# Transformer blocks: forget-gated, memory, differential attention, convolution, gated FFN, expert routing

A Trainium2 kernel in Tile, and a series of changes to it. Each change is traced through the code, then its result is given.

The kernel runs 256 tokens through a chain of blocks and keeps the residual in the SBUF tile `h`. A `Stream` loads weights ahead and splits them into high and low parts, and in `gemm_col` and `gemm_row` `mm3` forms each product with them on TensorE from three matmuls into PSUM; the eight banks are single-slot tags `b0` to `b7`. In the first block `gemm_col` projects queries, keys, values and gates, and `soft_head` runs each head as three stages: logits with softmax, transpose, and product with the values. `pipeline` interleaves the stages of 16 heads while the generator `bg0`, advanced by `bg.pump`, issues the remaining projections between them. The framework inserts the semaphores from the traced order of reads and writes, so the place of each pump in the code fixes which write precedes which read.

## The inputs

The reference program's inputs, by name, type and shape:

~~~text
x: float32 [1, 256, 1024]
mem: float32 [1, 256, 1024]
norm_mix: float32 [2, 1024]
norm_mem: float32 [2, 1024]
norm_ffn: float32 [2, 1024]
w_mem_kv: float32 [2, 1024, 512]
g_mq: float32 [2, 64]
g_mk: float32 [2, 64]
fox_w_in: float32 [1, 1024, 2572]
fox_b_f: float32 [1, 12]
fox_g_q: float32 [1, 64]
fox_g_k: float32 [1, 64]
fox_w_out: float32 [1, 1024, 1024]
conv_w_in: float32 [1, 1024, 1792]
conv_b_in: float32 [1, 1536]
conv_dw: float32 [1, 31, 768]
conv_dw_b: float32 [1, 768]
conv_ln_g: float32 [1, 768]
conv_ln_b: float32 [1, 768]
conv_w_out: float32 [1, 1024, 1024]
ffn_w_gate: float32 [1, 1024, 2816]
ffn_w_up: float32 [1, 1024, 2816]
ffn_w_down: float32 [1, 2816, 1024]
moe_router: float32 [1, 1024, 8]
moe_w_gate: float32 [1, 8, 1024, 3584]
moe_w_up: float32 [1, 8, 1024, 3584]
moe_w_down: float32 [1, 8, 3584, 1024]
c_2: float32 [1, 1024]
ada_w_2: float32 [1, 1024, 6144]
ada_b_2: float32 [1, 6144]
mix_norm_g_2: float32 [1, 1024]
w_in_2: float32 [1, 1024, 3072]
lambda_q1_2: float32 [1, 64]
lambda_k1_2: float32 [1, 64]
lambda_q2_2: float32 [1, 64]
lambda_k2_2: float32 [1, 64]
diff_subln_g_2: float32 [1, 128]
w_out_2: float32 [1, 1024, 1024]
ffn_norm_g_2: float32 [1, 1024]
w_ff1_2: float32 [1, 1024, 4096]
w_ff2_2: float32 [1, 4096, 1024]
final_norm_g_2: float32 [1024]
~~~

## The kernel

This version passes the check below. Parts that the changes do not touch are left out, as marked.

~~~python
import math
from contextlib import ExitStack
import numpy as np
import concourse.bass as bass
import concourse.tile as tile
from concourse import mybir
from concourse._compat import with_exitstack
F32 = mybir.dt.float32
F32R = mybir.dt.float32r
BF = mybir.dt.bfloat16
I32 = mybir.dt.int32
U32 = mybir.dt.uint32
AF = mybir.ActivationFunctionType
OP = mybir.AluOpType
AX = mybir.AxisListType
PSUM = bass.MemoryType.PSUM
DRAM = bass.MemoryType.DRAM
D = 1024
KD = 8
T = 256
EPS = 1e-6
NEG = -1e30
FFN_W = 2816
EXP_W = 3584
FF2_W = 4096
NE = 8
NB, NC = 3, 4
PT = (11, 12, 12, 12, 13, 20)
MQ_AT = 2
class Ring:
    def __init__(self, slots):
        self.slots = list(slots)
    def alloc(self, shape, dtype, name):
# ... lines 34 to 36 left out
        return pool.tile(shape, dtype, name=name, tag=tag, bufs=1)
    def add(self, slots):
        self.slots = list(slots) + self.slots
    def drop(self, pool):
        self.slots = [s for s in self.slots if s[0] is not pool]
class Spec:
    def __init__(self, parts, a, b, na):
        self.parts, self.a, self.b, self.na = parts, a, b, na
class Stream:
    def __init__(self, nc, specs, raw, hi, lo, ahead):
        self.nc, self.specs = nc, specs
        self.raw, self.hi, self.lo, self.ahead = raw, hi, lo, ahead
# ... lines 49 to 89 left out
    def run_ahead(self, n=None):
        lim = min(self.ndone + (self.ahead if n is None else n), len(self.units))
        while self.npr < lim and all(self.owner.get(r.slots[0], -1) < self.ndone for r in (self.hi, self.lo)):
            self.prep()
# ... lines 94 to 99 left out
    def grow(self, pool, n):
        self.hi.add([(pool, f"h{i}") for i in range(n)])
        self.lo.add([(pool, f"l{i}") for i in range(n)])
# ... lines 103 to 108 left out
    def done(self, n):
        self.ndone += n
        self.run_ahead()
def two_blocks(tc, A, out):
    nc = tc.nc
    top = ExitStack()
    const = top.enter_context(tc.tile_pool(name="const", bufs=1))
    keep = top.enter_context(tc.tile_pool(name="keep", bufs=1))
    ringA = top.enter_context(tc.tile_pool(name="ringA", bufs=1))
    hlA = top.enter_context(tc.tile_pool(name="hlA", bufs=1))
    psp = top.enter_context(tc.tile_pool(name="psp", bufs=1, space=PSUM))
    dram = top.enter_context(tc.tile_pool(name="dram", bufs=1, space=DRAM))
    top.enter_context(tc.manual_schedule())
    def bank(i, shape=(128, 512)):
        return psp.tile(list(shape), F32, name=f"b{i}", tag=f"b{i}", bufs=1)
    V, S, G, PE = nc.vector, nc.scalar, nc.gpsimd, nc.tensor
    def col(w, c0, n):
        v = w.rearrange("(k p) n -> p k n", p=128)
        if n == 512:
            return [Spec([(v[:, k:k + 4, c0:c0 + n], 0, n)], 4, n, 2) for k in (0, 4)]
        if n == 256:
            return [Spec([(v[:, :, c0:c0 + n], 0, n)], 8, n, 4)]
        return [Spec([(v[:, k:k + 4, c0:c0 + n], 0, n)], 4, n, 2) for k in (0, 4)]
    def rows(w, r0, n):
        return [Spec([(w[r:r + 256, :].rearrange("(c p) n -> p c n", p=128), 0, D)], 2, D, 1)
                for r in range(r0, r0 + n, 256)]
    def blocks(n):
        return [(c, min(512, n - c)) for c in range(0, n, 512)]
    specs = []
    fw = A["fox_w_in"][0]
    for c0, n in ((2304, 268), (0, 512), (512, 512), (1024, 512), (1536, 512)):
        specs += col(fw, c0, n)
    specs += col(A["w_mem_kv"][0], 0, 512) + col(fw, 2048, 256)
    specs += rows(A["fox_w_out"][0], 0, D)
    def ffn_blocks(width):
        b = blocks(width)
        return b[-1:] + b[:-1] if b[-1][1] < 512 else b
    def ffn_specs(gs, down, width):
        r, prev = [], None
        for c0, n in ffn_blocks(width):
            for g in gs:
                r += col(g, c0, n)
            if prev is not None:
                r += rows(down, *prev)
            prev = (c0, n)
        return r + rows(down, *prev)
    specs += ffn_specs((A["ffn_w_gate"][0], A["ffn_w_up"][0]), A["ffn_w_down"][0], FFN_W)
    cw = A["conv_w_in"][0]
    cv = cw.rearrange("(k p) n -> p k n", p=128)
    specs += col(A["w_mem_kv"][1], 0, 512)
    for c in range(6):
        if c == MQ_AT:
            specs += col(cw, 1536, 256)
        specs.append(Spec([(cv[:, :, c * 128:c * 128 + 128], 0, 128),
                           (cv[:, :, 768 + c * 128:768 + c * 128 + 128], 128, 256)], 8, 256, 4))
# ... lines 164 to 180 left out
    W = Stream(nc, specs, raw, Ring([(hlA, f"h{i}") for i in range(5)]),
               Ring([(hlA, f"l{i}") for i in range(5)]), 4)
    x_in = A["x"][0].rearrange("(b p) d -> b p d", p=128)
    h = keep.tile([128, 2, D], F32, name="h")
    growp = top.enter_context(tc.tile_pool(name="grow", bufs=2))
    def pool(es, name, bufs, side=None):
        return es.enter_context(tc.tile_pool(name=name, bufs=bufs, side=side, reuse_waits="tile"))
    def grow_load(ap, eng=None):
        g = growp.tile([128, D], F32, name="grow")
        (eng or nc.sync).dma_start(g, ap[None, :].to_broadcast([128, D]))
        return g
# ... lines 192 to 196 left out
    jp = const.tile([128, 128], I32, name="jp")
    G.iota(jp, pattern=[[1, 128]], base=0, channel_multiplier=-1)
    ident = const.tile([128, 128], F32, name="ident")
    V.tensor_scalar(ident, jp, 0.0, None, op0=OP.is_equal)
    identb = const.tile([128, 128], BF, name="identb")
    V.tensor_scalar(identb, jp, 0.0, None, op0=OP.is_equal)
    causal = const.tile([128, 128], BF, name="causal")
    V.tensor_scalar(causal, jp, 0.0, NEG, op0=OP.is_gt, op1=OP.mult)
    utri = const.tile([128, 128], F32, name="utri")
    V.tensor_scalar(utri, jp, 0.0, None, op0=OP.is_ge)
    ones = const.tile([128, 128], F32, name="ones")
    V.memset(ones, 1.0)
    mhalf = const.tile([128, 16], F32, name="mhalf")
    G.memset(mhalf, -0.5)
    onec = ones[:, 0:1]
    bfx = const.tile([128, 12], F32, name="bfx")
    nc.sync.dma_start(bfx, A["fox_b_f"][0][None, :].to_broadcast([128, 12]))
    NR = 108
    prm = const.tile([NR, 128], F32, name="prm")
    G.memset(prm, 1.0)
    R = {}
# ... lines 218 to 238 left out
    P = const.tile([128, NR], F32, name="P")
    gsc = const.tile([128, 4], F32, name="gsc")
    dwc = const.tile([128, 6, 31], F32, name="dwc")
    def param_columns():
        b = bank(7)
        PE.transpose(b[:, 0:NR], prm, ident[0:NR, 0:NR])
        S.activation(P, b[:, 0:NR], AF.Copy)
        V.memset(gsc, 1.0)
        V.tensor_scalar(gsc[0:64, 0:1], P[0:64, R["fgq"]:R["fgq"] + 1], 0.125, None, op0=OP.mult)
        for i in range(2):
            V.tensor_scalar(gsc[0:64, 1 + i:2 + i], P[0:64, R[f"gmq{i}"]:R[f"gmq{i}"] + 1], 0.125,
                            None, op0=OP.mult)
    def pc(name, j=0, n=128):
        return P[0:n, R[name] + j:R[name] + j + 1]
    work = top.enter_context(tc.tile_pool(name="work", bufs=2))
    def rstd(ss, n, m):
        v = work.tile([128, 16], F32, name="var", bufs=4)
        V.tensor_scalar(v[:, 0:n], ss, 1.0 / m, EPS, op0=OP.mult, op1=OP.add)
        r = work.tile([128, 16], F32, name="rst", bufs=4)
        G.tensor_tensor(r[:, 0:n], v[:, 0:n], mhalf[:, 0:n], op=OP.pow)
        return r[:, 0:n]
    def row_norm(src, dst, grow=None):
        ss = work.tile([128, 1], F32, name="ss", bufs=4)
# ... lines 262 to 267 left out
    def split(src, hi_, lo_):
        S.activation(hi_, src, AF.Copy)
        V.tensor_tensor(lo_, src, hi_.bitcast(F32), op=OP.subtract)
    def turn(src, n, th, tl, k0, tb, banks):
        for g in range(0, n, 4):
            m = min(4, n - g)
            b = bank(banks[(g // 4) % len(banks)])
            for j in range(m):
                PE.transpose(b[:, j * 128:j * 128 + 128], src[:, (g + j) * 128:(g + j) * 128 + 128], ident)
            v = b.rearrange("p (j t) -> p j t", t=128)[:, 0:m]
            sl = slice(tb * 128, tb * 128 + 128)
            split(v, th[:, k0 + g:k0 + g + m, sl], tl[:, k0 + g:k0 + g + m, sl])
    def mm3(o, xh, xl, wh, wl, first, last):
        PE.matmul(o, xh, wh, start=first, stop=False)
        PE.matmul(o, xl, wh, start=False, stop=False)
        PE.matmul(o, xh, wl, start=False, stop=last)
    def gemm_col(o, xt, n, tbs=(0, 1), outer=False):
        th, tl = xt
        nu = 8 // (4 if n == 256 else 2)
        na = 8 // nu
        def one(u, i, tb):
            wh, wl = u
            for kk in range(na):
                k = i * na + kk
                mm3(o[tb], th[:, k, tb * 128:tb * 128 + 128], tl[:, k, tb * 128:tb * 128 + 128],
                    wh[:, kk, :], wl[:, kk, :], k == 0, k == 7)
        if outer:
            us = W.take(nu)
            for tb in tbs:
                for i, u in enumerate(us):
                    one(u, i, tb)
                    if tb == tbs[-1]:
                        W.done(1)
                    yield
        else:
            for i in range(nu):
                u = W.take(1)[0]
                for tb in tbs:
                    one(u, i, tb)
                    if tb == tbs[-1]:
                        W.done(1)
                    yield
    def gemm_row(o, ht, chunks, first, last, outer=False, tbs=(0, 1)):
        th, tl = ht
        nch = len(chunks)
        def one(u, i, tb):
            wh, wl = u
            c = chunks[i]
            for n in range(2):
                mm3(o[tb][n], th[:, c, tb * 128:tb * 128 + 128], tl[:, c, tb * 128:tb * 128 + 128],
                    wh[:, 0, n * 512:n * 512 + 512], wl[:, 0, n * 512:n * 512 + 512],
                    first and i == 0, last and i == nch - 1)
        if outer:
            us = W.take(nch)
            for tb in tbs:
                for i, u in enumerate(us):
                    one(u, i, tb)
                    if tb == tbs[-1]:
                        W.done(1)
                    yield
        else:
            for i in range(nch):
                u = W.take(1)[0]
                for tb in tbs:
                    one(u, i, tb)
                    if tb == tbs[-1]:
                        W.done(1)
                    yield
    def run(g):
        for _ in g:
            pass
    class Bg:
        def __init__(self, g=None):
            self.g = g
        def pump(self, n=1):
            for _ in range(n):
                if self.g is None:
                    return
                try:
                    next(self.g)
                except StopIteration:
                    self.g = None
# ... lines 350 to 352 left out
    scr = top.enter_context(tc.tile_pool(name="scr", bufs=2))
    lv = ExitStack()
    xtp = [pool(lv, "xtp", 2)]
    def new_xt():
        return (xtp[0].tile([128, 8, T], F32R, name="xth"), xtp[0].tile([128, 8, T], F32R, name="xtl"))
    def norm_only(src, grow, xn=None):
        if xn is None:
            xn = scr.tile([128, D], F32, name="xn")
        row_norm(src, xn, grow)
        return xn
    def norm_turn(src, grow, xt, tb, banks):
        turn(norm_only(src, grow), 8, xt[0], xt[1], 0, tb, banks)
    def heads_stats(pss, nh):
        ss = work.tile([128, 16], F32, name="ssh")
        for i, ps in enumerate(pss):
            sq = work.tile([128, 512], F32, name="sq")
            S.activation(sq[:, 0:nh * 64], ps, AF.Square)
            V.reduce_sum(ss[:, i * nh:i * nh + nh], sq[:, 0:nh * 64].rearrange("p (h d) -> p h d", d=64),
                         axis=AX.X)
        return rstd(ss[:, 0:len(pss) * nh], len(pss) * nh, 64)
    def heads_apply(ps, r, nh, dst):
        V.tensor_tensor(dst, ps.rearrange("p (h d) -> p h d", d=64),
                        r[:, :, None].to_broadcast([128, nh, 64]), op=OP.mult)
    def run_with(g, hooks):
        i = 0
        for _ in g:
            i += 1
            if i in hooks:
                hooks[i]()
# ... lines 382 to 386 left out
    def soft_head(ap, qT, kT, vv, kd, hq, causal_mask, Lb, O, oc, vcol, rinv, ri, vw=64,
                  copy=None):
        n0 = 128 if causal_mask is not None else 256
        L = bank(Lb)
        PE.matmul(L[:, 0:n0], qT[0:kd, hq, 0:128], kT[0:kd, hq, 0:n0], start=True,
                  stop=causal_mask is None)
        if causal_mask is not None:
            PE.matmul(L[:, 0:128], identb, causal_mask, start=False, stop=True)
        PE.matmul(L[:, n0:n0 + 256], qT[0:kd, hq, 128:256], kT[0:kd, hq, 0:256], start=True,
                  stop=causal_mask is None)
        if causal_mask is not None:
            PE.matmul(L[:, n0 + 128:n0 + 256], identb, causal_mask, start=False, stop=True)
        cell = {}
        def stats():
            mx = work.tile([128, 2], F32, name="mx", bufs=3)
            V.reduce_max(mx[:, 0:1], L[:, 0:n0], axis=AX.X, negate=True)
            V.reduce_max(mx[:, 1:2], L[:, n0:n0 + 256], axis=AX.X, negate=True)
            p = cell["p"] = ap.tile([128, 512], F32, name="p", bufs=3)
            S.activation(p[:, 0:n0], L[:, 0:n0], AF.Exp, bias=mx[:, 0:1], accum_out=rinv[:, 0, ri:ri + 1])
            S.activation(p[:, n0:n0 + 256], L[:, n0:n0 + 256], AF.Exp, bias=mx[:, 1:2],
                         accum_out=rinv[:, 1, ri:ri + 1])
            return second
        def second():
            nb = n0 // 128 + 2
            b = L
            for j in range(nb):
                PE.transpose(b[:, j * 128:j * 128 + 128], cell["p"][:, j * 128:j * 128 + 128], ident)
            pT = ap.tile([128, 512], F32, name="pT")
            (copy or V.tensor_copy)(pT[:, 0:nb * 128], b[:, 0:nb * 128])
            def third():
                n = n0 // 128
                for tb, js in ((0, range(n)), (1, range(n, n + 2))):
                    js = list(js)
                    for i, j in enumerate(js):
                        PE.matmul((O() if callable(O) else O)[tb][:, oc:oc + vw], pT[:, j * 128:j * 128 + 128],
                                  vv[:, j - js[0], vcol:vcol + vw], start=i == 0, stop=i == len(js) - 1)
            return third
        return stats
    def o_norm(ap, O, rinv, h0, nh, tb, w=64):
        n = nh * w
        V.reciprocal(rinv[:, tb, h0:h0 + nh], rinv[:, tb, h0:h0 + nh])
        o = ap.tile([128, 512], F32, name="on")
        V.tensor_tensor(o[:, 0:n].rearrange("p (h d) -> p h d", d=w),
                        O[tb][:, 0:n].rearrange("p (h d) -> p h d", d=w),
                        rinv[:, tb, h0:h0 + nh, None].to_broadcast([128, nh, w]), op=OP.mult)
        return o
    def mem_load(i, m):
        g = grow_load(A["norm_mem"][i])
        for tb in range(2):
            nc.sync.dma_start(m[:, tb], A["mem"][0, tb * 128:tb * 128 + 128])
        return g, [m[:, 0], m[:, 1]]
    def mem_norm(gr):
        r = []
        for m in gr[1]:
            ss = work.tile([128, 1], F32, name="ss", bufs=4)
            x = scr.tile([128, D], F32, name="xn")
            S.activation(x, m, AF.Square, accum_out=ss)
            r.append(rstd(ss, 1, D))
        for m, q in zip(gr[1], r):
            V.scalar_tensor_tensor(m, m, q, gr[0], op0=OP.mult, op1=OP.mult)
        return gr[1]
    def mem_kv(i, o, mkT, mv, ap, Tb):
        r = heads_stats([o[tb][:, 0:256] for tb in range(2)], 4)
        for tb in range(2):
            S.activation(mv[:, tb], o[tb][:, 256:512], AF.Copy)
        def apply():
            kn = [ap.tile([128, 4, 64], F32, name="kn") for tb in range(2)]
            for tb in range(2):
                heads_apply(o[tb][:, 0:256], r[:, 4 * tb:4 * tb + 4], 4, kn[tb])
            def fin():
                for tb in range(2):
                    heads_turn(kn[tb], 64, 4, pc(f"gmk{i}", n=64), mkT, tb, bank(Tb[tb]))
            return fin
        return apply
    def mq_heads(i, o, mqT, ap, Tb):
        r = heads_stats(o, 4)
        def apply():
            qn = [ap.tile([128, 4, 64], F32, name="kn") for tb in range(2)]
            for tb in range(2):
                heads_apply(o[tb], r[:, 4 * tb:4 * tb + 4], 4, qn[tb])
            def fin():
                for tb in range(2):
                    heads_turn(qn[tb], 64, 4, gsc[0:64, 1 + i:2 + i], mqT, tb, bank(Tb[tb]))
            return fin
        return apply
    def pipeline(jobs, lag, after={}):
        q2, q3 = [], []
        n = len(jobs)
        for i in range(n + lag + 1):
            if 0 <= i - lag < n:
                q3.append(q2.pop(0)())
            if 0 <= i - lag - 1 < n:
                q3.pop(0)()
                if i - lag - 1 in after:
                    after[i - lag - 1]()
            if i < n:
                st = jobs[i]()
                yield
                q2.append(st())
            else:
                yield
            yield
    po = ExitStack()
    op_ = pool(po, "atto", 2)
    ph = ExitStack()
    ap = pool(ph, "att", 2)
    a1 = pool(ph, "att1", 1)
    u0 = new_xt()
    mld = mem_load(0, a1.tile([128, 2, D], F32, name="memn"))
    xn0 = norm_only(h[:, 0], gmix0)
    W.run_ahead(2)
    turn(xn0, 8, u0[0], u0[1], 0, 0, [0, 1])
    xn1 = norm_only(h[:, 1], gmix0)
    qT = a1.tile([66, 12, T], F32, name="qT")
    kT = a1.tile([66, 12, T], F32, name="kT")
    vN = a1.tile([128, 2, 768], F32, name="vN")
    mqT = a1.tile([64, 4, T], F32, name="mqT")
    mkT = a1.tile([64, 4, T], F32, name="mkT")
    mv = a1.tile([128, 2, 256], F32, name="mv")
    dwr = [ap.tile([128, 512], F32, name="p", bufs=3) for i in range(2)]
    for i in range(2):
        nc.sync.dma_start(dwr[i][0:31, 0:384], A["conv_dw"][0, :, i * 384:i * 384 + 384])
    cs = a1.tile([128, 2, 12], F32, name="cs")
    ncs = a1.tile([128, 2, 12], F32, name="ncs")
    rinv = op_.tile([128, 2, 16], F32, name="rinv", bufs=1)
    lf = a1.tile([128, 2, 12], F32, name="lf")
    lt = a1.tile([128, 2, 12], F32, name="lt")
    o = [bank(4), bank(5)]
    g = gemm_col([o[0][:, 0:268], o[1][:, 0:268]], u0, 268, outer=True)
    for i in range(4):
        next(g)
    turn(xn1, 8, u0[0], u0[1], 0, 1, [2, 3])
    run(g)
    for tb in range(2):
        V.tensor_tensor(lf[:, tb], o[tb][:, 0:12], bfx, op=OP.add)
    st_ = {}
    st_["mq"] = mq_heads(0, [o[tb][:, 12:268] for tb in range(2)], mqT, ap, (6, 7))
    V.scalar_tensor_tensor(lt, lf, -1.0, lf, op0=OP.mult, op1=OP.max)
    S.activation(lt, lt, AF.Exp, scale=-1.0)
    S.activation(lt, lt, AF.Ln, bias=onec)
    def forget():
        V.scalar_tensor_tensor(lf, lf, 0.0, lt, op0=OP.min, op1=OP.subtract)
        st_["mq"] = st_["mq"]()
    def columns():
        param_columns()
        b = bank(6)
        for c in range(6):
            PE.transpose(b[:, c * 32:c * 32 + 31], dwr[c // 3][0:31, c % 3 * 128:c % 3 * 128 + 128],
                         ident[0:31, 0:31])
        S.activation(dwc, b[:, 0:192].rearrange("p (c w) -> p c w", w=32)[:, :, 0:31], AF.Copy)
    def cumulate():
        cb = bank(7)
        PE.matmul(cb[:, 0:12], utri, lf[:, 0], start=True, stop=True)
        PE.matmul(cb[:, 12:24], ones, lf[:, 0], start=True, stop=False)
        PE.matmul(cb[:, 12:24], utri, lf[:, 1], start=False, stop=True)
        V.tensor_copy(cs, cb[:, 0:24].rearrange("p (b h) -> p b h", b=2))
        V.tensor_scalar(ncs, cs, -1.0, None, op0=OP.mult)
    o = [bank(2), bank(3)]
    run_with(gemm_col(o, u0, 512), {2: forget, 7: cumulate})
    def qk_block(o, qh, kh):
        nh = qh[1] + kh[1]
        r = heads_stats(o, 8)
        qas = []
        for tb in range(2):
            qa = ap.tile([128, 8, 66], F32, name="qa")
            G.memset(qa[:, :, 64:66], 1.0)
            if qh[1]:
                G.tensor_copy(qa[:, 0:qh[1], 65], cs[:, tb, qh[0]:qh[0] + qh[1]])
            if kh[1]:
                G.tensor_copy(qa[:, qh[1]:nh, 64], ncs[:, tb, kh[0]:kh[0] + kh[1]])
            qas.append(qa)
        def apply():
            for tb in range(2):
                heads_apply(o[tb], r[:, 8 * tb:8 * tb + 8], 8, qas[tb][:, :, 0:64])
        def fin(bks=(6, 7)):
            for tb in range(2):
                qa = qas[tb]
                for g in range(0, nh, 4):
                    b = bank(bks[(g // 4) % 2])
                    if g < qh[1]:
                        heads_turn(qa[:, g:g + 4], 66, 4, gsc[0:66, 0:1], qT[:, qh[0] + g:qh[0] + g + 4], tb, b)
                    else:
                        heads_turn(qa[:, g:g + 4], 66, 4, P[0:66, R["fgk"]:R["fgk"] + 1],
                                   kT[:, kh[0] + g - qh[1]:kh[0] + g - qh[1] + 4], tb, b)
        return apply, fin
    ap_, fin = qk_block(o, (0, 8), (0, 0))
    o = [bank(0), bank(1)]
    run_with(gemm_col(o, u0, 512), {1: columns, 3: lambda: st_["mq"](), 4: ap_, 8: fin})
    ap_, fin = qk_block(o, (8, 4), (0, 4))
    mx_ = mem_norm(mld)
    mT = new_xt()
    o = [bank(2), bank(3)]
    def turn_mem0(tb):
        turn(mx_[tb], 8, mT[0], mT[1], 0, tb, [4, 5])
    run_with(gemm_col(o, u0, 512), {4: ap_, 6: lambda: turn_mem0(0), 8: fin})
    ap_, fin = qk_block(o, (0, 0), (4, 8))
    OO = {}
    oT = []
    acc0 = [[], []]
    def bg0():
        ov, om = [bank(0), bank(1)], [bank(6), bank(7)]
        yield from gemm_col(ov, u0, 512)
        g = gemm_col(om, mT, 512)
        next(g)
        yield
        for tb in range(2):
            S.activation(vN[:, tb, 0:512], ov[tb], AF.Copy)
        yield from g
        ob = [bank(0), bank(1)]
        ov = [ob[0][:, 0:256], ob[1][:, 0:256]]
        g = gemm_col(ov, u0, 256)
        next(g)
        yield
        f = mem_kv(0, om, mkT, mv, ap, (6, 7))
        next(g)
        yield
        next(g)
        f = f()
        yield
        run(g)
        yield
        for tb in range(2):
            S.activation(vN[:, tb, 512:768], ov[tb], AF.Copy)
        f()
        while not oT:
            yield
        acc0[0] += [bank(0), bank(1)]
        acc0[1] += [bank(6), bank(7)]
        yield from gemm_row(acc0, oT[0], [0, 1, 2, 3], True, False, outer=True)
    bg = Bg(bg0())
    bg.pump(3)
    turn_mem0(1)
    ap_()
    bg.pump(3)
    def O_of(half):
        if half not in OO:
            OO[half] = [bank(4), bank(5)]
        return OO[half]
    def fox_job(i):
        return lambda: soft_head(ap, qT, kT, vN, 66, i, causal, 2 + i % 2, lambda: O_of(i // 8), (i % 8) * 64,
                                 i * 64, rinv, i)
    def mem_job(i):
        return lambda: soft_head(ap, mqT, mkT, mv, 64, i, None, 2 + i % 2, lambda: O_of(1), (4 + i) * 64,
                                 i * 64, rinv, 12 + i)
    jobs = [fox_job(i) for i in range(12)] + [mem_job(i) for i in range(4)]
    j1 = jobs[1]
    def with_turns():
        x = j1()
        fin((4, 5))
        return x
    jobs[1] = with_turns
    on = {}
    def half0():
        for tb in range(2):
            on[tb] = o_norm(op_, OO[0], rinv, 0, 8, tb)
    def half0_turn():
        oT.append(new_xt())
        for tb in range(2):
            turn(on[tb], 4, oT[0][0], oT[0][1], 0, tb, [6 + tb])
    for i, _ in enumerate(pipeline(jobs, 1, {7: half0, 8: half0_turn})):
        if i % 2 == 0 or i // 2 % 5 in (0, 1, 3):
            bg.pump(1)
    oT = oT[0]
    for tb in range(2):
        on[tb] = o_norm(op_, OO[1], rinv, 8, 8, tb)
    bg.finish()
    def residual(acc, tb):
        for n in range(2):
            V.tensor_tensor(h[:, tb, n * 512:n * 512 + 512], h[:, tb, n * 512:n * 512 + 512],
                            acc[tb][n], op=OP.add)
    def out_proj(xt, order, add, norm, turned, acc, bks, more=0):
        es = ExitStack()
        if more:
            hlB = pool(es, "hlB", 1, "right")
            W.grow(hlB, more)
        g = gemm_row(acc, xt, order, False, True, outer=True)
        for i in range(len(order)):
            next(g)
        if more:
            W.shrink(hlB)
        add(acc, 0)
        x0 = norm(0)
        for i in range(min(5, len(order))):
            next(g)
        turned(x0, 0, bks[0:2])
        run(g)
        if more:
            W.clear_of(hlB)
        es.close()
        add(acc, 1)
        x1 = norm(1)
        return lambda: turned(x1, 1, bks[2:4])
    ph.close()
    z0 = new_xt()
    gffn0 = grow_load(A["norm_ffn"][0])
    for tb in range(2):
        turn(on[tb], 4, oT[0], oT[1], 4, tb, [2 + tb])
    t1 = out_proj(oT, [4, 5, 6, 7], residual, lambda tb: norm_only(h[:, tb], gffn0),
                  lambda x, tb, bk: turn(x, 8, z0[0], z0[1], 0, tb, bk), acc0, (2, 3, 4, 5))
    po.close()
    def ffn(xt, width, gated, t1, finish, tick=lambda: None, free=lambda b: None, near_end=lambda: None):
        with ExitStack() as es:
            fp = pool(es, "ffn", 2)
            acc = [[bank(4), bank(5)], [bank(6), bank(7)]]
            prev = None
            rot = 0
            bl = ffn_blocks(width)
            def ticked(g):
                for _ in g:
                    tick()
            for fi, (c0, n) in enumerate(bl):
                gv = [bank(rot)[:, 0:n], bank(rot + 1)[:, 0:n]]
                g = gemm_col(gv, xt, n, outer=fi == 0)
                if fi == 0:
                    for i in range(2 if n == 256 else 4):
                        next(g)
                    t1()
                ticked(g)
                hn = [fp.tile([128, 512], F32, name=f"sg{tb}") for tb in range(2)]
                for tb in range(2):
                    S.activation(hn[tb][:, 0:n], gv[tb], AF.Silu if gated else AF.Relu)
                if gated:
                    r2 = (rot + 2) % 4
                    gv = [bank(r2)[:, 0:n], bank(r2 + 1)[:, 0:n]]
                    ticked(gemm_col(gv, xt, n))
                for tb in range(2):
                    V.tensor_tensor(hn[tb][:, 0:n], gv[tb], hn[tb][:, 0:n], op=OP.mult)
                free(rot if gated else 2)
                if prev is not None:
                    ticked(gemm_row(acc, prev[0], list(range(prev[1] // 128)), prev[2], False))
                ht = (fp.tile([128, 4, T], F32R, name="hth"), fp.tile([128, 4, T], F32R, name="htl"))
                for tb in range(2):
                    turn(hn[tb], n // 128, ht[0], ht[1], 0, tb, [(rot if gated else 2) + tb])
                prev = (ht, n, fi == 0)
                rot = (rot + 2) % 4 if gated else 0
            near_end()
            g = gemm_row(acc, prev[0], list(range(prev[1] // 128)), False, True, outer=True)
            for i in range(prev[1] // 128):
                next(g)
            finish(acc, 0)
            run(g)
            finish(acc, 1)
    colsA = const.tile([128, 48], F32, name="colsA")
    ad = ExitStack()
    adp = pool(ad, "ada", 2)
    cs2 = adp.tile([128, 8], F32, name="cs2", bufs=1)
# ... lines 733 to 736 left out
    def ada_load(i):
        if i < 24:
            t = adp.tile([128, 4, 512], F32, name="adw")
            nc.sync.dma_start(t, av[:, (i % 2) * 4:(i % 2) * 4 + 4, (i // 2) * 512:(i // 2) * 512 + 512])
            ada_t[i] = t
    def ada():
        for j in range(12):
            m = adp.tile([128, 512], F32, name="adm", bufs=3)
# ... lines 745 to 766 left out
    gd = dram.tile([16, 128], F32, name="gd")
# ... lines 768 to 777 left out
    def adtick():
# ... lines 779 to 782 left out
        if adg.g is None and "ld" not in m1_:
            m1_["ld"] = mem_load(1, adp.tile([128, 4, 512], F32, name="adw").rearrange(
                "p a (b n) -> p (a b n)", b=1).rearrange("p (t d) -> p t d", t=2))
    def adfree(bk):
        ada_sum(bk)
        left[0] -= 1
        if left[0] == 0:
            adg.finish()
            ada_sum(bk)
            V.tensor_tensor(colsA, colsA, P[:, R["adab"]:R["adab"] + 48], op=OP.add)
            adtick()
            m1_["x"] = mem_norm(m1_["ld"])
            gr = adp.tile([8, 2, 128], F32, name="gr", bufs=1)
            b = bank(bk)
            for i in range(2):
                PE.transpose(b[0:8, i * 128:i * 128 + 128], colsA[:, 16 + 24 * i:24 + 24 * i], ident)
            S.activation(gr, b[0:8, 0:256].rearrange("p (a b) -> p a b", a=2), AF.Copy)
            for i in range(2):
                nc.sync.dma_start(gd[8 * i:8 * i + 8], gr[:, i])
    def turn_mem():
        nonlocal gmix1
        m1_["t"] = new_xt()
        for tb in range(2):
            turn(m1_["x"][tb], 8, m1_["t"][0], m1_["t"][1], 0, tb, [2 * tb, 2 * tb + 1])
        gmix1 = grow_load(A["norm_mix"][1])
    ffn(z0, FFN_W, True, t1, fin0, adtick, adfree, turn_mem)
    ad.close()
    ph = ExitStack()
    cp = pool(ph, "conv", 1)
    ap = pool(ph, "att2", 2)
    mkT = cp.tile([64, 4, T], F32, name="mkT")
    mqT = cp.tile([64, 4, T], F32, name="mqT")
    mv = cp.tile([128, 2, 256], F32, name="mv")
    rinv = cp.tile([128, 2, 4], F32, name="rinv")
    om = [bank(4), bank(5)]
    run_with(gemm_col(om, m1_["t"], 512), {3: lambda: turn(xs[0], 8, u1[0], u1[1], 0, 0, [2, 3])})
    turn(xs[1], 8, u1[0], u1[1], 0, 1, [2, 3])
    uT = cp.tile([128, 6, 30 + T], F32, name="uT")
    G.memset(uT[:, :, 0:30], 0.0)
    vT = cp.tile([128, 6, T], F32, name="vT")
    diag = {}
    tapb = bank(3)
    def diagonals(c):
        diag[c] = []
        for w in range(PT[c]):
            d = ap.tile([128, 128], F32, name="dh", bufs=33)
            S.activation(d, ident, AF.Copy, scale=dwc[:, c, w:w + 1])
            diag[c].append(d)
            yield
    def pe_taps(c):
# ... lines 833 to 838 left out
    def dve_taps(c):
        v2 = ap.tile([128, T], F32, name="v2")
# ... lines 841 to 853 left out
    O = [ob4[:, 0:256], ob4[:, 256:512]]
# ... lines 855 to 859 left out
    def conv_in(c, tick):
# ... lines 861 to 874 left out
        sg = ap.tile([128, T], F32, name="sg")
        S.activation(sg, b[:, T:2 * T], AF.Sigmoid, bias=pc("bin", 6 + c))
        V.scalar_tensor_tensor(uT[:, c, 30:30 + T], b[:, 0:T], pc("bin", c), sg, op0=OP.add, op1=OP.mult)
    def tap_end(c, b):
        V.tensor_tensor(vT[:, c], vT[:, c], b[:, c % 2 * T:c % 2 * T + T], op=OP.add)
# ... lines 880 to 942 left out
    dg = cp.tile([128, T], F32, name="dg")
# ... lines 944 to 952 left out
    ph.close()
    rb = ExitStack()
    m1 = pool(rb, "moe1", 1, "right")
    ringB = pool(rb, "ringB", 1, "right")
    zN = m1.tile([128, 2, D], F32, name="zN")
    W.raw.add([(ringB, f"r{i}") for i in range(NB)])
# ... lines 959 to 962 left out
    wr = m1.tile([128, 8, 8], F32, name="wr")
    nc.gpsimd.dma_start(wr, A["moe_router"][0].rearrange("(k p) e -> p k e", p=128))
    wrh = m1.tile([128, 8, 8], F32R, name="wrh")
    wrl = m1.tile([128, 8, 8], F32R, name="wrl")
    split(wr, wrh, wrl)
    iota = m1.tile([128, 256], F32, name="iota")
    G.iota(iota, pattern=[[1, 256]], base=0, channel_multiplier=0, allow_small_or_imprecise_dtypes=True)
    ustr = m1.tile([128, 128], F32, name="ustr")
    V.tensor_scalar(ustr, jp, 0.0, None, op0=OP.is_gt)
    out_proj(mix, [0, 1, 2, 3, 4, 5], residual, lambda tb: norm_only(h[:, tb], gffn1, zN[:, tb]),
             lambda x, tb, bk: turn(x, 8, zT[0], zT[1], 0, tb, bk), accc, (0, 1, 2, 3), 3)()
    lg = m1.tile([128, 2, 8], F32, name="lg")
    sel = m1.tile([128, 2, 8], F32, name="sel")
    gate = m1.tile([128, 2, 8], F32, name="gate")
    place = m1.tile([128, 2, 8], F32, name="place")
    mxi = m1.tile([128, 2, 8], U32, name="mxi")
    mxv = m1.tile([128, 2, 8], F32, name="mxv")
    mxf = m1.tile([128, 2, 8], F32, name="mxf")
    gg = m1.tile([128, 2, 4], F32, name="gg")
    oh2 = m1.tile([128, 2, 8], F32, name="oh2")
# ... lines 983 to 1019 left out
    def gather(e, base):
        xe = (mp.tile([128, 8, 128], F32R, name="xeh"), mp.tile([128, 8, 128], F32R, name="xel"))
        p = mp.tile([128, 2, 128], F32, name="oneh")
# ... lines 1023 to 1035 left out
        pt = mp.tile([128, 256], F32, name="ptok")
        S.activation(pt, b[:, 0:256], AF.Copy)
        return xe, pt
    def combine(e, acc, pt):
        y = scr.tile([128, D], F32, name="xn")
# ... lines 1041 to 1050 left out
    def overflow():
        cnt = m1.tile([128, 8], F32, name="cnt")
# ... lines 1053 to 1055 left out
        mxc = m1.tile([128, 1], F32, name="mxc")
        V.tensor_copy(cnt, b[:, 0:8])
        V.reduce_max(mxc, cnt, axis=AX.X)
        mci = m1.tile([128, 1], I32, name="mci")
# ... lines 1060 to 1062 left out
        def wt2():
            return scr.tile([128, 2, 512], F32, name="xn")
        with tc.If(most > 128):
            for e in range(NE):
                xe, pt = gather(e, 128)
                acc = [bank(4), bank(5)]
                for fi, (c0, n) in enumerate(blocks(EXP_W)):
# ... lines 1070 to 1081 left out
                    sg = mp.tile([128, 512], F32, name="sg")
                    S.activation(sg, gu[0], AF.Silu)
                    V.tensor_tensor(sg, gu[1], sg, op=OP.mult)
                    ht = (mp.tile([128, 4, 128], F32R, name="hth"), mp.tile([128, 4, 128], F32R, name="htl"))
# ... lines 1086 to 1100 left out
    for e in range(NE):
        xe = xes[e][0]
        for fi, (c0, n) in enumerate(bl):
# ... lines 1104 to 1106 left out
            sg = mp.tile([128, 512], F32, name="sg")
            S.activation(sg, gb, AF.Silu)
            run(gemm_col([ub], xe, n, tbs=(0,)))
            V.tensor_tensor(sg, ub, sg, op=OP.mult)
            if prev is not None:
                pe_, pacc, pht, pfi = prev
                run(gemm_row([pacc], pht, list(range(4)), pfi == 0, pfi == len(bl) - 1, tbs=(0,)))
                if pfi == len(bl) - 1:
                    combine(pe_, pacc, xes.pop(pe_)[1])
            if fi == 0:
                acc = [bank(4), bank(5)]
            ht = (mp.tile([128, 4, 128], F32R, name="hth"), mp.tile([128, 4, 128], F32R, name="htl"))
            turn(sg, 4, ht[0], ht[1], 0, 0, [rot])
            prev = (e, acc, ht, fi)
            if fi == 4 and e + 1 < NE:
                xes[e + 1] = gather(e + 1, 0)
    pe_, pacc, pht, pfi = prev
    run(gemm_row([pacc], pht, list(range(4)), False, True, tbs=(0,)))
    combine(pe_, pacc, xes.pop(pe_)[1])
    mo.close()
    rb.close()
    xtp[0] = pool(lv, "xtp2", 2)
    gcol = const.tile([128, 16], F32, name="gcol")
    for i, nm in enumerate(("mixg", "ffng")):
        V.scalar_tensor_tensor(gcol[:, 8 * i:8 * i + 8], colsA[:, 8 + 24 * i:16 + 24 * i], 1.0,
                               P[:, R[nm]:R[nm] + 8], op0=OP.add, op1=OP.mult)
    def mod_norm(tb):
        xn = scr.tile([128, D], F32, name="xn")
        row_norm(h[:, tb], xn)
        return xn
    def mod_turn(i, xn, xt, tb, banks):
        sl = slice(tb * 128, tb * 128 + 128)
        for g in range(2):
            b = bank(banks[g])
            for j in range(4):
                PE.transpose(b[:, j * 128:j * 128 + 128], xn[:, (g * 4 + j) * 128:(g * 4 + j) * 128 + 128], ident)
            y = work.tile([128, 512], F32, name="sq")
            for j in range(4):
                k = g * 4 + j
                S.activation(y[:, j * 128:j * 128 + 128], b[:, j * 128:j * 128 + 128], AF.Identity,
                             scale=gcol[:, 8 * i + k:8 * i + k + 1], bias=colsA[:, 24 * i + k:24 * i + k + 1])
            yv = y.rearrange("p (j t) -> p j t", t=128)
            hv, lv_ = xt[0][:, g * 4:g * 4 + 4, sl], xt[1][:, g * 4:g * 4 + 4, sl]
            V.tensor_copy(hv, yv)
            V.tensor_tensor(lv_, yv, hv.bitcast(F32), op=OP.subtract)
# ... lines 1152 to 1158 left out
    rope = a1.tile([128, 2, 2, 64], F32, name="rope")
    nc.gpsimd.dma_start(rope[:, 0], A["rope_cos"].rearrange("(b p) d -> p b d", p=128))
    nc.gpsimd.dma_start(rope[:, 1], A["rope_sin"].rearrange("(b p) d -> p b d", p=128))
    lamr = a1.tile([128, 4, 64], F32, name="lamr")
    for i, nm in enumerate(("lambda_q1_2", "lambda_k1_2", "lambda_q2_2", "lambda_k2_2")):
        nc.gpsimd.dma_start(lamr[:, i], A[nm].to_broadcast([128, 64]))
    subg = a1.tile([128, 128], F32, name="subg")
# ... lines 1166 to 1168 left out
    nlam = a1.tile([128, 4], F32, name="nlam")
# ... lines 1170 to 1174 left out
    nlt = a1.tile([128, 128], F32, name="nlt")
    V.tensor_scalar(nlt, jp, 0.0, -1.0, op0=OP.is_le, op1=OP.mult)
    nones = a1.tile([128, 128], F32, name="nones")
    V.memset(nones, -1.0)
    strict = a1.tile([128, 128], BF, name="strict")
    V.tensor_scalar(strict, jp, 0.0, NEG, op0=OP.is_le, op1=OP.mult)
    chunkm = a1.tile([128, 128], BF, name="chunkm")
# ... lines 1182 to 1184 left out
    sqT = sp_.tile([64, 8, T], F32, name="qa", bufs=1)
    skT = sp_.tile([64, 8, T], F32, name="ka", bufs=1)
    sv = sp_.tile([128, 2, 512], F32, name="sv", bufs=1)
    dqk = [a1.tile([128, 2, 512], F32, name=f"dqk{i}") for i in range(2)]
    dv = a1.tile([128, 2, 512], F32, name="dv")
    def plain(o, tb, dst, scale):
        q = ap.tile([128, 512], F32, name="nat")
        S.activation(q, o, AF.Copy, scale=scale)
        def fin(bks):
            for g in range(2):
                heads_turn(q.rearrange("p (h d) -> p h d", d=64)[:, g * 4:g * 4 + 4], 64, 4, 1.0,
                           dst[:, g * 4:g * 4 + 4], tb, bank(bks[g]))
# ... lines 1197 to 1211 left out
    def rotate(i, ob):
        for tb in range(2):
            pv = ob[tb].rearrange("p (h d) -> p h d", d=64)
            t2 = ap.tile([128, 8, 64], F32, name="rot")
# ... lines 1216 to 1230 left out
    def bg2():
# ... lines 1232 to 1245 left out
        for i, nm in enumerate(("qa", "ka")):
            dT[i] = sp_.tile([64, 8, T], F32, name=nm, bufs=1)
# ... lines 1248 to 1250 left out
    O = []
    for g in range(2):
        Z, A1 = [], []
        for i in range(4):
# ... lines 1255 to 1263 left out
            t = sp_.tile([128, 384], F32, name="ab")
# ... lines 1265 to 1268 left out
        for i in range(4):
            S.activation(A1[i], A1[i], AF.Ln, bias=onec)
            s_ = sp_.tile([128, 384], F32, name="spl")
# ... lines 1272 to 1281 left out
        if g == 0:
            O = [bank(6), bank(7)]
# ... lines 1284 to 1290 left out
    os_ = [ap.tile([128, 512], F32, name="on") for tb in range(2)]
# ... lines 1292 to 1310 left out
    def diff_job(hh):
        ps_, Ls = [], []
        def first():
            for m in range(2):
                L = bank(2 + 2 * (hh % 2) + m)
# ... lines 1316 to 1321 left out
        def stats():
            sm = work.tile([128, 2, 2], F32, name="sm2", bufs=3)
            for m in range(2):
                L = Ls[m]
                mx = work.tile([128, 2], F32, name="mx", bufs=3)
                V.reduce_max(mx[:, 0:1], L[:, 0:128], axis=AX.X, negate=True)
                V.reduce_max(mx[:, 1:2], L[:, 128:384], axis=AX.X, negate=True)
                p = sp_.tile([128, 384], F32, name="ab")
# ... lines 1330 to 1340 left out
        def second():
# ... lines 1342 to 1344 left out
            wT = sp_.tile([128, 384], F32, name="spl")
# ... lines 1346 to 1355 left out
    for i in range(6):
# ... lines 1357 to 1371 left out
        if 0 <= i - 2 < 4:
            dj[i - 2][4](wts[i - 2])
            bg.pump(1)
    bg.finish()
    acc2[1] = [bank(2), bank(3)]
    od = []
    for tb in range(2):
        sq = work.tile([128, 512], F32, name="sq")
        S.activation(sq, O2[tb], AF.Square)
        ss = work.tile([128, 8], F32, name="ssh")
        V.reduce_sum(ss[:, 0:4], sq.rearrange("p (h d) -> p h d", d=128), axis=AX.X)
        od.append(rstd(ss[:, 0:4], 4, 128))
    for tb in range(2):
        o_ = ap.tile([128, 512], F32, name="on")
        ov = o_.rearrange("p (h d) -> p h d", d=128)
        V.tensor_tensor(ov, O2[tb].rearrange("p (h d) -> p h d", d=128),
                        od[tb][:, :, None].to_broadcast([128, 4, 128]), op=OP.mult)
        V.tensor_tensor(ov, ov, subg[:, None, :].to_broadcast([128, 4, 128]), op=OP.mult)
        od[tb] = o_
    run(sbg[0])
    for tb in range(2):
        turn(od[tb], 4, mix2[0], mix2[1], 0, tb, [4 + tb])
    ph.close()
    def gated_residual(acc, tb, gate_row):
        for n in range(2):
            t = work.tile([128, 512], F32, name="sq")
            sl = slice(n * 512, n * 512 + 512)
            V.tensor_tensor(t, acc[tb][n], gate_row[:, sl], op=OP.mult)
            V.tensor_tensor(h[:, tb, sl], h[:, tb, sl], t, op=OP.add)
    def gd_row(i):
        g = growp.tile([128, D], F32, name="grow")
        nc.gpsimd.dma_start(g, gd[8 * i:8 * i + 8].rearrange("a b -> (a b)")[None, :].to_broadcast([128, D]))
        return g
    f2 = new_xt()
    gm = gd_row(0)
    gf = gd_row(1)
    t1 = out_proj(mix2, [0, 1, 2, 3], lambda acc, tb: gated_residual(acc, tb, gm), mod_norm,
                  lambda x, tb, bk: mod_turn(1, x, f2, tb, bk), acc2, (4, 5, 6, 7))
    gfin = grow_load(A["final_norm_g_2"], nc.gpsimd)
    def fin2(acc, tb):
        gated_residual(acc, tb, gf)
        xn = scr.tile([128, D], F32, name="xn")
        row_norm(h[:, tb], xn, gfin)
        nc.sync.dma_start(out[0, tb * 128:tb * 128 + 128], xn)
    ffn(f2, FF2_W, False, t1, fin2)
    lv.close()
    top.close()
def consts():
    inv = np.float32(1.0) / np.power(np.float32(10000.0), np.arange(0, 64, 2, dtype=np.float32) / np.float32(64))
# ... lines 1421 to 1425 left out
_INS = ['x', 'mem', 'norm_mix', 'norm_mem', 'norm_ffn', 'w_mem_kv', 'g_mq', 'g_mk', 'fox_w_in', 'fox_b_f',
# ... lines 1427 to 1431 left out
def kernel(**inputs):
# ... lines 1433 to 1439 left out
    for name, a in [(n, inputs[n]) for n in _INS] + list(consts().items()):
        a = _np.ascontiguousarray(a)
        arrays[f"in_{name}_dram"] = a
        args[name] = nc.dram_tensor(f"in_{name}_dram", a.shape, _mybir.dt.from_np(a.dtype),
                                    kind="ExternalInput").ap()
    out = nc.dram_tensor("out_0_dram", (1, 256, 1024), _mybir.dt.float32, kind="ExternalOutput").ap()
# ... lines 1446 to 1450 left out
~~~

## The check

Each version is built for the chip and then run in the instruction-level simulator with its race detector on. The run must end, and the outputs must be finite and agree with the reference within bounds. A version can fail by a data race (a PSUM bank conflict among them), a semaphore race, a deadlock, NaN or inf, wrong values, a read of memory that it has not written, or a refusal by the build. The simulator fills memory that was never written with NaN and refuses most reads of bytes that still belong to an earlier tile. Tile gives a tile its slot at its first write; tiles of one tag take their slots in the order in which the code first writes them, while other ready work may be reordered; a deadlock over slots is found when the kernel is built.

## Change 1, to the kernel above

This one passes the check and is taken as given; a later change starts from it.

~~~diff
--- before.py
+++ after.py
@@ -109,7 +109,7 @@
     def done(self, n):
         self.ndone += n
         self.run_ahead()
-def two_blocks(tc, A, out):
+def two_blocks(tc, A, out, stop=None):
     nc = tc.nc
     top = ExitStack()
     const = top.enter_context(tc.tile_pool(name="const", bufs=1))
~~~

## Change 2, to the kernel above

~~~diff
--- before.py
+++ after.py
@@ -617,22 +617,22 @@
     bg.pump(3)
     turn_mem0(1)
     ap_()
-    bg.pump(3)
+    bg.pump(2)
     def O_of(half):
         if half not in OO:
             OO[half] = [bank(4), bank(5)]
         return OO[half]
     def fox_job(i):
-        return lambda: soft_head(ap, qT, kT, vN, 66, i, causal, 2 + i % 2, lambda: O_of(i // 8), (i % 8) * 64,
+        return lambda: soft_head(ap, qT, kT, vN, 66, i, causal, 2 + i % 2, O_of(i // 8), (i % 8) * 64,
                                  i * 64, rinv, i)
     def mem_job(i):
-        return lambda: soft_head(ap, mqT, mkT, mv, 64, i, None, 2 + i % 2, lambda: O_of(1), (4 + i) * 64,
+        return lambda: soft_head(ap, mqT, mkT, mv, 64, i, None, 2 + i % 2, O_of(1), (4 + i) * 64,
                                  i * 64, rinv, 12 + i)
     jobs = [fox_job(i) for i in range(12)] + [mem_job(i) for i in range(4)]
     j1 = jobs[1]
     def with_turns():
         x = j1()
-        fin((4, 5))
+        fin()
         return x
     jobs[1] = with_turns
     on = {}
~~~

The change pumps `bg0` one step less before the pipeline, calls `O_of` when a job starts, and lets `fin` use its default banks 6 and 7. Two things are to be checked: whether `bg0` writes `vN[:, tb, 0:512]` before the `third` of job 0 reads it, and whether the tiles of `fin` in banks 6 and 7 are finished before `om` is first written there.

A 512-wide `gemm_col` yields 8 times (4 units, 2 token blocks). Pump 9 of `bg0` therefore runs `next(g)` on `om`, and pump 10 issues `S.activation(vN[:, tb, 0:512], ov[tb], AF.Copy)`. Before the pipeline there are now 3 + 2 = 5 pumps. `pipeline` yields twice per trip and calls the `third` of job 0 in its trip 2, after yields 0, 1, 2 and 3. The pump condition holds at all four, which makes 9 pumps. The `third` of job 0 multiplies `pT` by `vv[:, j - js[0], vcol:vcol + vw]`, which is `vN[:, 0:2, 0:64]`, while the copy into `vN` waits for pump 10. The read stands ahead of the write in the traced order, so no dependency makes the read wait for it, and TensorE takes bytes that nothing has written.

`fin()` runs when job 1 starts, after pump 7, and its tiles take `b6` and `b7`, one slot each. `om` was named at pump 1 but gets its slots at its first writes, pumps 9 and 10, behind all of `fin`. That place holds. Calling `O_of` early moves no slot, since the first write to `OO[0]` is still in `third`.

Verdict: it reads memory that it has not written, or goes out of bounds.

Result: the version read memory that it had not written, or went out of bounds.

~~~text
RuntimeError: Attempt to read data for sbuf tensor vN_192 (id: 43) accessed memory that's uninitialized
~~~

## Change 3, on top of change 1

This one passes the check and is taken as given; later changes start from it.

~~~diff
--- before.py
+++ after.py
@@ -676,6 +676,11 @@
         add(acc, 1)
         x1 = norm(1)
         return lambda: turned(x1, 1, bks[2:4])
+    def dump():
+        for tb in range(2):
+            nc.sync.dma_start(out[0, tb * 128:tb * 128 + 128], h[:, tb])
+        lv.close()
+        top.close()
     ph.close()
     z0 = new_xt()
     gffn0 = grow_load(A["norm_ffn"][0])
@@ -684,6 +689,9 @@
     t1 = out_proj(oT, [4, 5, 6, 7], residual, lambda tb: norm_only(h[:, tb], gffn0),
                   lambda x, tb, bk: turn(x, 8, z0[0], z0[1], 0, tb, bk), acc0, (2, 3, 4, 5))
     po.close()
+    if stop == "fox":
+        t1()
+        return dump()
     def ffn(xt, width, gated, t1, finish, tick=lambda: None, free=lambda b: None, near_end=lambda: None):
         with ExitStack() as es:
             fp = pool(es, "ffn", 2)
@@ -807,6 +815,10 @@
         gmix1 = grow_load(A["norm_mix"][1])
     ffn(z0, FFN_W, True, t1, fin0, adtick, adfree, turn_mem)
     ad.close()
+    if stop == "ffn":
+        for tb in range(2):
+            turn(xs[tb], 8, u1[0], u1[1], 0, tb, [0, 1])
+        return dump()
     ph = ExitStack()
     cp = pool(ph, "conv", 1)
     ap = pool(ph, "att2", 2)
@@ -971,6 +983,9 @@
     V.tensor_scalar(ustr, jp, 0.0, None, op0=OP.is_gt)
     out_proj(mix, [0, 1, 2, 3, 4, 5], residual, lambda tb: norm_only(h[:, tb], gffn1, zN[:, tb]),
              lambda x, tb, bk: turn(x, 8, zT[0], zT[1], 0, tb, bk), accc, (0, 1, 2, 3), 3)()
+    if stop == "conv":
+        rb.close()
+        return dump()
     lg = m1.tile([128, 2, 8], F32, name="lg")
     sel = m1.tile([128, 2, 8], F32, name="sel")
     gate = m1.tile([128, 2, 8], F32, name="gate")
@@ -1126,6 +1141,8 @@
     mo.close()
     rb.close()
     xtp[0] = pool(lv, "xtp2", 2)
+    if stop == "moe":
+        return dump()
     gcol = const.tile([128, 16], F32, name="gcol")
     for i, nm in enumerate(("mixg", "ffng")):
         V.scalar_tensor_tensor(gcol[:, 8 * i:8 * i + 8], colsA[:, 8 + 24 * i:16 + 24 * i], 1.0,
@@ -1392,6 +1409,17 @@
     for tb in range(2):
         turn(od[tb], 4, mix2[0], mix2[1], 0, tb, [4 + tb])
     ph.close()
+    if stop in ("att2", "u2", "cols"):
+        v = out[0].rearrange("(p a) d -> p (a d)", p=128)
+        if stop == "att2":
+            nc.sync.dma_start(v, mix2[0].bitcast(F32).rearrange("p a b -> p (a b)"))
+        elif stop == "u2":
+            nc.sync.dma_start(v, u2[0].bitcast(F32).rearrange("p a b -> p (a b)"))
+        else:
+            nc.sync.dma_start(v[:, 0:48], colsA)
+        lv.close()
+        top.close()
+        return
     def gated_residual(acc, tb, gate_row):
         for n in range(2):
             t = work.tile([128, 512], F32, name="sq")
@@ -1407,6 +1435,9 @@
     gf = gd_row(1)
     t1 = out_proj(mix2, [0, 1, 2, 3], lambda acc, tb: gated_residual(acc, tb, gm), mod_norm,
                   lambda x, tb, bk: mod_turn(1, x, f2, tb, bk), acc2, (4, 5, 6, 7))
+    if stop == "mix2":
+        t1()
+        return dump()
     gfin = grow_load(A["final_norm_g_2"], nc.gpsimd)
     def fin2(acc, tb):
         gated_residual(acc, tb, gf)
~~~

## Change 4, on top of change 3

~~~diff
--- before.py
+++ after.py
@@ -542,7 +542,7 @@
         V.tensor_copy(cs, cb[:, 0:24].rearrange("p (b h) -> p b h", b=2))
         V.tensor_scalar(ncs, cs, -1.0, None, op0=OP.mult)
     o = [bank(2), bank(3)]
-    run_with(gemm_col(o, u0, 512), {2: forget, 7: cumulate})
+    run_with(gemm_col(o, u0, 512), {2: forget, 3: columns, 7: cumulate})
     def qk_block(o, qh, kh):
         nh = qh[1] + kh[1]
         r = heads_stats(o, 8)
~~~

The change adds a call of `columns` at step 3 of the first 512-wide `gemm_col` and keeps the later call. Two things are to be checked: whether `prm` and `dwr` still hold their data at the second call, so that `P`, `gsc` and `dwc` get the same values, and whether the added tiles in banks 6 and 7 are read out before `cumulate` and later users write there.

`dwr` takes two of the three slots of `name="p", bufs=3`, and `prm` is a tile of `const`. Between the two calls the code issues steps 4 to 8 of one `gemm_col`, `cumulate`, `qk_block(o, (0, 8), (0, 0))` and step 1 of the next `gemm_col`. The destinations there are banks 0, 2, 3 and 7, `cs`, `ncs`, statistics tiles, `qa` and the weight rings. The next `p` tile is made by `soft_head`, inside `pipeline`. Both calls therefore transpose the same data and apply the same constants. `gsc` passes through 1.0 again and ends at the same values before its first readers, `st_["mq"]()` at step 3 and `fin` at step 8.

Within each call `S.activation(P, b[:, 0:NR], AF.Copy)` empties bank 7 and the copy into `dwc` empties bank 6. Tags `b6` and `b7` have one slot each, so a later tile's first write waits for those reads. Bank 7 goes to `columns` (step 3), `cumulate` (step 7, emptied by `V.tensor_copy` into `cs`), `columns` (step 1), then the query turn (step 3). Each wait points at an instruction issued earlier, so the order is complete and free of circles.

Verdict: it passes the check.

Result: the version passed the check.

## Change 5, on top of change 3

~~~diff
--- before.py
+++ after.py
@@ -136,9 +136,9 @@
         return [(c, min(512, n - c)) for c in range(0, n, 512)]
     specs = []
     fw = A["fox_w_in"][0]
-    for c0, n in ((2304, 268), (0, 512), (512, 512), (1024, 512), (1536, 512)):
+    for c0, n in ((2304, 268), (0, 512), (512, 512), (1024, 512), (1536, 512), (2048, 256)):
         specs += col(fw, c0, n)
-    specs += col(A["w_mem_kv"][0], 0, 512) + col(fw, 2048, 256)
+    specs += col(A["w_mem_kv"][0], 0, 512)
     specs += rows(A["fox_w_out"][0], 0, D)
     def ffn_blocks(width):
         b = blocks(width)
@@ -542,7 +542,7 @@
         V.tensor_copy(cs, cb[:, 0:24].rearrange("p (b h) -> p b h", b=2))
         V.tensor_scalar(ncs, cs, -1.0, None, op0=OP.mult)
     o = [bank(2), bank(3)]
-    run_with(gemm_col(o, u0, 512), {2: forget, 7: cumulate})
+    run_with(gemm_col(o, u0, 512), {2: forget, 3: columns, 7: cumulate})
     def qk_block(o, qh, kh):
         nh = qh[1] + kh[1]
         r = heads_stats(o, 8)
@@ -571,7 +571,7 @@
         return apply, fin
     ap_, fin = qk_block(o, (0, 8), (0, 0))
     o = [bank(0), bank(1)]
-    run_with(gemm_col(o, u0, 512), {1: columns, 3: lambda: st_["mq"](), 4: ap_, 8: fin})
+    run_with(gemm_col(o, u0, 512), {1: lambda: st_["mq"](), 4: ap_, 8: fin})
     ap_, fin = qk_block(o, (8, 4), (0, 4))
     mx_ = mem_norm(mld)
     mT = new_xt()
@@ -584,32 +584,27 @@
     oT = []
     acc0 = [[], []]
     def bg0():
-        ov, om = [bank(0), bank(1)], [bank(6), bank(7)]
-        yield from gemm_col(ov, u0, 512)
-        g = gemm_col(om, mT, 512)
-        next(g)
+        ob = [bank(0), bank(1)]
+        yield from gemm_col(ob, u0, 512)
+        for tb in range(2):
+            S.activation(vN[:, tb, 0:512], ob[tb], AF.Copy)
+        obs = [bank(6)[:, 0:256], bank(7)[:, 0:256]]
+        yield from gemm_col(obs, u0, 256)
         yield
         for tb in range(2):
-            S.activation(vN[:, tb, 0:512], ov[tb], AF.Copy)
-        yield from g
+            S.activation(vN[:, tb, 512:768], obs[tb], AF.Copy)
         ob = [bank(0), bank(1)]
-        ov = [ob[0][:, 0:256], ob[1][:, 0:256]]
-        g = gemm_col(ov, u0, 256)
-        next(g)
+        yield from gemm_col(ob, mT, 512)
         yield
-        f = mem_kv(0, om, mkT, mv, ap, (6, 7))
-        next(g)
+        f = mem_kv(0, ob, mkT, mv, ap, (6, 7))
         yield
-        next(g)
         f = f()
         yield
-        run(g)
         yield
-        for tb in range(2):
-            S.activation(vN[:, tb, 512:768], ov[tb], AF.Copy)
         f()
         while not oT:
             yield
+        yield
         acc0[0] += [bank(0), bank(1)]
         acc0[1] += [bank(6), bank(7)]
         yield from gemm_row(acc0, oT[0], [0, 1, 2, 3], True, False, outer=True)
@@ -617,7 +612,7 @@
     bg.pump(3)
     turn_mem0(1)
     ap_()
-    bg.pump(3)
+    bg.pump(2)
     def O_of(half):
         if half not in OO:
             OO[half] = [bank(4), bank(5)]
~~~

The change moves the 256-wide `fox_w_in` block ahead of `w_mem_kv` in `specs`, moves `columns` earlier, reorders `bg0`, and pumps once less before the pipeline. Two things are to be checked: whether `bg0` issues the writes of `mkT` and `mv` before the first `mem_job` and its `third` read them, and whether `vN[:, tb, 0:512]` is written before the `third` of job 0 reads it.

In the new `bg0` the first `gemm_col` takes yields 1 to 8, the 256-wide one (2 units, 2 token blocks) 9 to 12, and a bare `yield` is 13. The `mT` product takes 14 to 21, and a bare `yield` is 22. Pump 23 runs `mem_kv`, which writes `mv`; pump 24 runs `f = f()`; pump 25 only reaches the second bare `yield`; pump 26 runs `f()`, whose `heads_turn` calls fill `mkT`.

Five pumps precede the pipeline. Job 12, the first `mem_job`, starts in trip 12, after yields 0 to 23. The 12 even indices all pump. Of the odd ones, `i // 2 % 5 in (0, 1, 3)` admits `i // 2` = 0, 1, 3, 5, 6, 8, 10 and 11, which is 8. That makes 25 pumps. `mv` is written, but `soft_head` reads `kT[0:kd, hq, 0:n0]` from `mkT` one pump before its write is issued, so the matmul takes unwritten bytes.

`vN[:, tb, 0:512]` is copied at pump 9. The `third` of job 0 follows yields 0 to 3, all pumping, hence 5 + 4 = 9 pumps. That place holds exactly.

Verdict: it reads memory that it has not written, or goes out of bounds.

Result: the version read memory that it had not written, or went out of bounds.

~~~text
RuntimeError: Attempt to read data for sbuf tensor mkT_194 (id: 45) accessed memory that's uninitialized
~~~

## Change 6, on top of change 3

~~~diff
--- before.py
+++ after.py
@@ -529,20 +529,20 @@
         st_["mq"] = st_["mq"]()
     def columns():
         param_columns()
-        b = bank(6)
+        b = bank(5)
         for c in range(6):
             PE.transpose(b[:, c * 32:c * 32 + 31], dwr[c // 3][0:31, c % 3 * 128:c % 3 * 128 + 128],
                          ident[0:31, 0:31])
         S.activation(dwc, b[:, 0:192].rearrange("p (c w) -> p c w", w=32)[:, :, 0:31], AF.Copy)
     def cumulate():
-        cb = bank(7)
+        cb = bank(4)
         PE.matmul(cb[:, 0:12], utri, lf[:, 0], start=True, stop=True)
         PE.matmul(cb[:, 12:24], ones, lf[:, 0], start=True, stop=False)
         PE.matmul(cb[:, 12:24], utri, lf[:, 1], start=False, stop=True)
         V.tensor_copy(cs, cb[:, 0:24].rearrange("p (b h) -> p b h", b=2))
         V.tensor_scalar(ncs, cs, -1.0, None, op0=OP.mult)
     o = [bank(2), bank(3)]
-    run_with(gemm_col(o, u0, 512), {2: forget, 7: cumulate})
+    run_with(gemm_col(o, u0, 512), {2: forget, 3: columns, 7: cumulate})
     def qk_block(o, qh, kh):
         nh = qh[1] + kh[1]
         r = heads_stats(o, 8)
~~~

The change moves a tile of `columns` to bank 5 and that of `cumulate` to bank 4, and adds an earlier call of `columns`. Two things are to be checked: whether every read of the `mq_heads` input in banks 4 and 5 is issued before those tiles are written, and whether the second `columns` call finds `prm` and `dwr` intact and rewrites `P`, `gsc` and `dwc` unchanged.

The tiles `o = [bank(4), bank(5)]` of the 268-wide product have three kinds of reader. The adds into `lf` and the `AF.Square` passes of `heads_stats` are issued before the next `gemm_col` begins. The last reader is `heads_apply` in the `apply` of `mq_heads`, called by `forget` at step 2; the function it returns reads `qn`, not `o`. The new bank 5 tile is first written by `columns` at step 3 and the bank 4 tile by `cumulate` at step 7. `b4` and `b5` have one slot each, so those writes wait for reads already issued. The list handed to `mq_heads` was built before `o` was rebound to banks 2 and 3.

The second `columns` comes at step 1 of the following `gemm_col`. The steps between write banks, `cs`, `ncs`, statistics, `qa` and the weight rings. `prm` is a `const` tile, and `dwr` keeps two of three `p` slots until `soft_head` runs. The same inputs give the same `P`, `gsc` and `dwc`, ahead of `st_["mq"]()` at step 3, the first reader of `gsc`. Bank 5 was emptied by the first copy into `dwc`, so its second tile gets the slot.

Verdict: it passes the check.

Result: the version passed the check.

## Change 7, on top of change 3

~~~diff
--- before.py
+++ after.py
@@ -136,9 +136,9 @@
         return [(c, min(512, n - c)) for c in range(0, n, 512)]
     specs = []
     fw = A["fox_w_in"][0]
-    for c0, n in ((2304, 268), (0, 512), (512, 512), (1024, 512), (1536, 512)):
+    for c0, n in ((2304, 268), (0, 512), (512, 512), (1024, 512), (1536, 512), (2048, 256)):
         specs += col(fw, c0, n)
-    specs += col(A["w_mem_kv"][0], 0, 512) + col(fw, 2048, 256)
+    specs += col(A["w_mem_kv"][0], 0, 512)
     specs += rows(A["fox_w_out"][0], 0, D)
     def ffn_blocks(width):
         b = blocks(width)
@@ -542,7 +542,7 @@
         V.tensor_copy(cs, cb[:, 0:24].rearrange("p (b h) -> p b h", b=2))
         V.tensor_scalar(ncs, cs, -1.0, None, op0=OP.mult)
     o = [bank(2), bank(3)]
-    run_with(gemm_col(o, u0, 512), {2: forget, 7: cumulate})
+    run_with(gemm_col(o, u0, 512), {2: forget, 3: columns, 7: cumulate})
     def qk_block(o, qh, kh):
         nh = qh[1] + kh[1]
         r = heads_stats(o, 8)
@@ -571,7 +571,7 @@
         return apply, fin
     ap_, fin = qk_block(o, (0, 8), (0, 0))
     o = [bank(0), bank(1)]
-    run_with(gemm_col(o, u0, 512), {1: columns, 3: lambda: st_["mq"](), 4: ap_, 8: fin})
+    run_with(gemm_col(o, u0, 512), {1: lambda: st_["mq"](), 4: ap_, 8: fin})
     ap_, fin = qk_block(o, (8, 4), (0, 4))
     mx_ = mem_norm(mld)
     mT = new_xt()
@@ -584,32 +584,27 @@
     oT = []
     acc0 = [[], []]
     def bg0():
-        ov, om = [bank(0), bank(1)], [bank(6), bank(7)]
-        yield from gemm_col(ov, u0, 512)
-        g = gemm_col(om, mT, 512)
-        next(g)
+        ob = [bank(0), bank(1)]
+        yield from gemm_col(ob, u0, 512)
+        for tb in range(2):
+            S.activation(vN[:, tb, 0:512], ob[tb], AF.Copy)
+        obs = [bank(6)[:, 0:256], bank(7)[:, 0:256]]
+        yield from gemm_col(obs, u0, 256)
         yield
         for tb in range(2):
-            S.activation(vN[:, tb, 0:512], ov[tb], AF.Copy)
-        yield from g
+            S.activation(vN[:, tb, 512:768], obs[tb], AF.Copy)
         ob = [bank(0), bank(1)]
-        ov = [ob[0][:, 0:256], ob[1][:, 0:256]]
-        g = gemm_col(ov, u0, 256)
-        next(g)
+        yield from gemm_col(ob, mT, 512)
         yield
-        f = mem_kv(0, om, mkT, mv, ap, (6, 7))
-        next(g)
+        f = mem_kv(0, ob, mkT, mv, ap, (6, 7))
         yield
-        next(g)
         f = f()
         yield
-        run(g)
         yield
-        for tb in range(2):
-            S.activation(vN[:, tb, 512:768], ov[tb], AF.Copy)
         f()
         while not oT:
             yield
+        yield
         acc0[0] += [bank(0), bank(1)]
         acc0[1] += [bank(6), bank(7)]
         yield from gemm_row(acc0, oT[0], [0, 1, 2, 3], True, False, outer=True)
@@ -617,7 +612,7 @@
     bg.pump(3)
     turn_mem0(1)
     ap_()
-    bg.pump(3)
+    bg.pump(2)
     def O_of(half):
         if half not in OO:
             OO[half] = [bank(4), bank(5)]
@@ -629,12 +624,12 @@
         return lambda: soft_head(ap, mqT, mkT, mv, 64, i, None, 2 + i % 2, lambda: O_of(1), (4 + i) * 64,
                                  i * 64, rinv, 12 + i)
     jobs = [fox_job(i) for i in range(12)] + [mem_job(i) for i in range(4)]
-    j1 = jobs[1]
+    j2 = jobs[2]
     def with_turns():
-        x = j1()
+        x = j2()
         fin((4, 5))
         return x
-    jobs[1] = with_turns
+    jobs[2] = with_turns
     on = {}
     def half0():
         for tb in range(2):
@@ -644,7 +639,7 @@
         for tb in range(2):
             turn(on[tb], 4, oT[0][0], oT[0][1], 0, tb, [6 + tb])
     for i, _ in enumerate(pipeline(jobs, 1, {7: half0, 8: half0_turn})):
-        if i % 2 == 0 or i // 2 % 5 in (0, 1, 3):
+        if i % 2 == 0 or i // 2 % 3 != 2 or i >= 24:
             bg.pump(1)
     oT = oT[0]
     for tb in range(2):
~~~

The change reorders `specs` and `bg0`, runs `columns` earlier, attaches `fin((4, 5))` to job 2 instead of job 1, and alters the pump schedule. Two things are to be checked: whether banks 4 and 5 are free of a live `OO[0]` when `fin` writes them, and whether `bg0` writes `mkT` before the first `mem_job` reads it.

In trip 2 `pipeline` calls the `third` of job 0 before `jobs[2]()`. That `third` calls `O_of(0)` and writes `OO[0]`, which takes the single slots of `b4` and `b5`. Then `with_turns` runs `fin((4, 5))`, whose first `heads_turn` needs a new `b4` tile to fill `kT` heads 4 to 7 (`kh` is `(4, 8)`).

The slot of `b4` is released after the last read of `OO[0]`: `o_norm(op_, OO[0], rinv, 0, 8, tb)` in `half0`, run after the `third` of job 7. It reads columns 0 to 511, and columns 256 to 319 come from the `third` of job 4. Job 4's logits read `kT` head 4, which `fin` has yet to write. So `fin` waits for `b4`, `b4` for `half0`, `half0` for job 4, and job 4 for `fin`: one slot, a closed circle.

The second place is broken too. `bg0` fills `mkT` at pump 26, while job 12 starts after 5 + 12 + 8 = 25 pumps, since odd indices below 24 pump only when `i // 2 % 3 != 2`. That read would fail only in a run; the circle is found when the kernel is built.

Verdict: it deadlocks.

Result: the version deadlocked.

~~~text
DeadlockException: Deadlock detected!
Tile wraw_937 (needed by I-938, InstDMACopy from kernel.py::68) is waiting for a slot of tag 'r0' of pool 'ringA' (bufs=1); all of that tag's slots are held by wraw_607.
Tile b4_844 (needed by I-845, InstMatmult from kernel.py::384) is waiting for a slot of tag 'b4' (without tag= or offset=, a tile's tag is its name) of pool 'psp' (bufs=1); all of that tag's slots are held by b4_834.
If the tiles on a line above must be live at the same time, raise bufs= for their tag or give some of them another tag.
  line 1472, in kernel: with _tile.TileContext(nc) as tc:
~~~
